# A change to a kernel

A Trainium2 kernel in raw Bass. Each change is traced through the code before it is run; then its result is given, and at the end why.

## The inputs

From the reference program:

~~~python
D_MODEL = 1024
BATCH = 1
SEQ = 512
DEPTH = 2
DEC_BATCH = 1
DEC_SEQ = 32
PAST_LEN = 256
CHUNK = 64
Q_BLOCK = 128
N_HEADS = 8
HEAD_DIM = 64
V_DIM = 2 * HEAD_DIM
ATTN_QK = N_HEADS * HEAD_DIM
ATTN_V = N_HEADS * V_DIM
D_LRU = D_MODEL
LRU_BLOCKS = 16
LRU_BW = D_LRU // LRU_BLOCKS
CONV_W = 4
LRU_C = 8.0
D_FF = 4 * D_MODEL
EPS = 1e-6
NEG = -1e30
IN_SIZES = (ATTN_QK, ATTN_QK, ATTN_QK, ATTN_QK, ATTN_V, D_LRU, D_LRU, D_MODEL, D_MODEL)
D_IN = 4 * ATTN_QK + ATTN_V + 2 * D_LRU + 2 * D_MODEL
kernel_name = "hybrid_diffattn_rglru_streaming_step"
_drawn_inputs = setup_inputs
def setup_inputs(seed: int = 0) -> dict:
    key = jax.random.key(seed)
    ks = jax.random.split(key, 32)
    f32 = jnp.float32
    nrm = lambda k, s, sc: jax.random.normal(k, s, f32) * sc
    gain = lambda k, s: 1.0 + 0.05 * jax.random.normal(k, s, f32)
    u = jax.random.uniform(ks[20], (DEPTH, D_LRU), f32, 0.9, 0.999)
    a_base = u ** (1.0 / LRU_C)
    lru_lambda = jnp.log(a_base) - jnp.log1p(-a_base)
    return {
        'x_prompt': nrm(ks[0], (BATCH, SEQ, D_MODEL), 1.0),
        'x_sample': nrm(ks[1], (DEC_BATCH, DEC_SEQ, D_MODEL), 1.0),
        'cache_k': nrm(ks[2], (DEPTH, DEC_BATCH, PAST_LEN, 2 * N_HEADS, HEAD_DIM), 1.0),
        'cache_v': nrm(ks[3], (DEPTH, DEC_BATCH, PAST_LEN, N_HEADS, V_DIM), 1.0),
        'state_conv': nrm(ks[4], (DEPTH, DEC_BATCH, CONV_W - 1, D_LRU), 1.0),
        'state_lru': nrm(ks[5], (DEPTH, DEC_BATCH, D_LRU), 0.5),
        'w_in': nrm(ks[6], (DEPTH, D_MODEL, D_IN), D_MODEL ** -0.5),
        'lambda_q1': nrm(ks[7], (DEPTH, HEAD_DIM), 0.1),
        'lambda_k1': nrm(ks[8], (DEPTH, HEAD_DIM), 0.1),
        'lambda_q2': nrm(ks[9], (DEPTH, HEAD_DIM), 0.1),
        'lambda_k2': nrm(ks[10], (DEPTH, HEAD_DIM), 0.1),
        'g_sub': gain(ks[11], (DEPTH, V_DIM)),
        'conv_w': nrm(ks[12], (DEPTH, CONV_W, D_LRU), CONV_W ** -0.5),
        'conv_b': nrm(ks[13], (DEPTH, D_LRU), 0.01),
        'w_rg': nrm(ks[14], (DEPTH, LRU_BLOCKS, LRU_BW, LRU_BW), LRU_BW ** -0.5),
        'b_rg': nrm(ks[15], (DEPTH, D_LRU), 0.01),
        'w_ig': nrm(ks[16], (DEPTH, LRU_BLOCKS, LRU_BW, LRU_BW), LRU_BW ** -0.5),
        'b_ig': nrm(ks[17], (DEPTH, D_LRU), 0.01),
        'lru_lambda': lru_lambda,
        'w_branch_attn': nrm(ks[18], (DEPTH, ATTN_V, D_MODEL), ATTN_V ** -0.5),
        'w_branch_lru': nrm(ks[19], (DEPTH, D_LRU, D_MODEL), D_LRU ** -0.5),
        'w_out': nrm(ks[21], (DEPTH, D_MODEL, D_MODEL), D_MODEL ** -0.5),
        'w_up': nrm(ks[22], (DEPTH, D_MODEL, D_FF), D_MODEL ** -0.5),
        'w_down': nrm(ks[23], (DEPTH, D_FF, D_MODEL), D_FF ** -0.5),
        'g_mix_pre': gain(ks[24], (DEPTH, D_MODEL)),
        'g_mix_post': gain(ks[25], (DEPTH, D_MODEL)),
        'g_mlp_pre': gain(ks[26], (DEPTH, D_MODEL)),
        'g_mlp_post': gain(ks[27], (DEPTH, D_MODEL)),
    }
def setup_inputs(seed=0):
    import zlib
    import numpy as np
    out = dict(_drawn_inputs(seed))
    spreads = {}
    factors = {'lambda_q2': 3.328, 'b_rg': 29.665, 'b_ig': 8.0}
    for name, (base, spread) in spreads.items():
        noise = np.random.default_rng([zlib.crc32(name.encode()), seed]).standard_normal(out[name].shape)
        drawn = base * np.exp(spread * noise) if base else spread * noise
        out[name] = __import__('jax').numpy.asarray(drawn.astype(out[name].dtype))
    for name, factor in factors.items():
        out[name] = (out[name] * factor).astype(out[name].dtype)
    return out
~~~

## The kernel

This version passes the check below. Parts that the changes do not touch are left out, as marked.

~~~python
import math
from contextlib import ExitStack
import concourse.bass as bass
from concourse import mybir
P = 128
ALU = mybir.AluOpType
ACT = mybir.ActivationFunctionType
F32 = mybir.dt.float32
F32R = mybir.dt.float32r
EPS = 1e-6
NHEAD = 8
HD = 64
# ... lines 13 to 15 left out
KT = 8
NS = 32
NP_ = 512
NT = NS + NP_
HT = NT // 2
# ... lines 21 to 31 left out
HW = (288, 256)
HC = (slice(0, 288), slice(288, 544))
# ... lines 34 to 40 left out
def need(eng, sem, value, first=False):
    if first or isinstance(value, int) and value <= 0:
        return
    eng.wait_ge(sem, value)
class TileNo:
    def __init__(self, value, slot, hi=None, held=None, deep=False, apart=0):
        self.value, self.slot, self.deep, self.apart = value, slot, deep, apart
        self.hi = (slot if deep else slot % 2) if hi is None else hi
        self.held = (0 if deep else value - 1) if held is None else held
# ... lines 50 to 55 left out
def hybrid_encoder(nc, A, out):
    DEPTH = A["w_in"].shape[0]
    with ExitStack() as ctx:
        base = (nc.sbuf_base + 31) // 32 * 32
        arena = {}
        def at(name, shape, dt, offset):
            size = 4
            for s in shape[1:]:
                size *= s
            assert offset + size <= nc.sbuf_usable_end, (name, offset + size)
            arena[name] = (offset, size)
            return nc.alloc_sbuf_tensor_at(name, shape, dt, offset=offset)
# ... lines 68 to 78 left out
        def sem(name):
            return ctx.enter_context(nc.semaphore(name))
        TILE = NT * 4
        X = sb("X", [P, KT, NT])
# ... lines 83 to 85 left out
        W_HI_AT = room(2 * KT * P * 4)
        S_AT = room(14592)
        w_hi = at("w_hi", [P, 5, KT, P], F32R, W_HI_AT)
# ... lines 89 to 94 left out
        gs = sb("gs", [P, 2])
        neg_lam = sb("neg_lam", [P, 2])
        eps_col = sb("eps_col", [P, 1])
        warm = sb("warm", [P, 1])
        rs_tok = sb("rs_tok", [P, 5])
        mx = sb("mx", [P, 2, 4])
        neg_mx = sb("neg_mx", [P, 2, 4])
        lsum = sb("lsum", [P, 2, 4])
        rl = sb("rl", [P, 2, 4])
        rl2 = sb("rl2", [P, 2, 2])
        rs = sb("rs", [P, NT])
        last = sb("last", [P, 2, 8, KT])
        w_gate = sb("w_gate", [P, 2, 2, P])
        T = sb("T", [P, 2, NT])
# ... lines 109 to 114 stand in the diff
        O = at("O", [P, KT, NT], F32, BIG)
        o_lo = at("o_lo", [P, KT, NT], F32R, BIG)
        h_sample = at("h_sample", [P, KT, 2, NS], F32R, BIG + 7 * TILE)
        L = at("L", [P, KT, NT], F32, BIG + KT * TILE)
        l_lo = at("l_lo", [P, KT, NT], F32R, BIG + KT * TILE)
        GA = at("GA", [P, KT, NT], F32, BIG + 2 * KT * TILE)
        m_lo = at("m_lo", [P, KT, NT], F32R, BIG + 2 * KT * TILE)
        qk_hi = at("qk_hi", [P, 4, NT], F32R, BIG + 3 * KT * TILE)
        qk_lo = at("qk_lo", [P, 4, NT], F32R, BIG + 3 * KT * TILE + 4 * TILE)
        GB = at("GB", [P, KT, NT], F32, BIG + 3 * KT * TILE)
# ... lines 125 to 130 stand in the diff
        pk_lo = at("pk_lo", [P, 2, PAST], F32R, V_AT + 12288)
        pv_hi = at("pv_hi", [P, 2, 2 * VD], F32R, V_AT + 14336)
        pv_lo = at("pv_lo", [P, 2, 2 * VD], F32R, V_AT + 16384)
        o_hi = at("o_hi", [P, KT, NT], F32R, V_AT)
        Y = at("Y", [P, KT, NT], F32, V_AT)
        s1 = at("s1", [P, 1792], F32, S_AT)
        s2 = at("s2", [P, 1024], F32, S_AT + 7168)
        pt_lo = at("pt_lo", [P, 1024], F32R, S_AT + 10496)
        stage = at("stage", [P, 2, 5, P], F32, S_AT + 4096)
        sq_o = at("sq_o", [P, NT], F32, S_AT + 9216)
        rr_end = at("rr_end", [P, NT], F32, S_AT + 9216 + TILE)
        R_AT = room(7 * 552 * 4)
# ... lines 143 to 150 left out
        acc_x = at("acc_x", [P, NT], F32, R_AT)
        acc_y = at("acc_y", [P, NT], F32, R_AT + 4576)
        sq = at("sq", [P, 2, NT], F32, R_AT + 4576 + TILE)
        rn = at("rn", [P, NT], F32, R_AT + 4576 + 3 * TILE)
        r2q = at("r2q", [P, NT], F32, R_AT + 4576 + 4 * TILE)
        x_in = at("x_in", [P, 5, KT * P], F32, BIG)
        rows = at("rows", [32, KT * P], F32, BIG + 5 * 4096)
        lq = at("lq", [P, 2, 4, HD], F32, BIG + 6 * 4096)
        lprod = at("lprod", [P, HD], F32, BIG + 7 * 4096)
        lsc = at("lsc", [P, 8, KT * 2], F32, BIG + 7 * 4096 + 256)
        gain_row = at("gain_row", [KT, P], F32, BIG + 7 * 4096 + 1024)
        y_out = at("y_out", [P, 5, 2, 512], F32, BIG)
        last_t = at("last_t", [P, P], F32, BIG + 5 * 4096)
        PJ = ctx.enter_context(nc.psum_tensor("PJ", [P, 2, 2, 512], F32))
        PX = ctx.enter_context(nc.psum_tensor("PX", [P, 4, 512], F32))
        w_landed = [sem(f"w_landed{i}") for i in range(WR + 1)]
        w_hi_ready, w_lo_ready, tile_done, evacuated = map(sem, ("w_hi_ready", "w_lo_ready", "tile_done", "evacuated"))
        x_landed = [sem(f"x_landed{g}") for g in range(5)]
        par_landed, lam_landed, gain_landed, gain_turned, gain_ready = map(sem, ("par_landed", "lam_landed", "gain_landed", "gain_turned", "gain_ready"))
        small_landed, x_in_act, x_in_dve = map(sem, ("small_landed", "x_in_act", "x_in_dve"))
        const_step, ident_ready = sem("const_step"), sem("ident_ready")
        lambda_chain, param_chain = sem("lambda_chain"), sem("param_chain")
        x_turned, par_turned, par_step, lam_step, lam_act = map(
            sem, ("x_turned", "par_turned", "par_step", "lam_step", "lam_act"))
        h_sample_ready = sem("h_sample_ready")
        h_hi_ready, h_lo_ready, x_squared, x_summed, x_ssq, x_rs = map(
            sem, ("h_hi_ready", "h_lo_ready", "x_squared", "x_summed", "x_ssq", "x_rs"))
        y_squared, y_summed, y_ssq, y_rs, y_scaled, x_new = map(
            sem, ("y_squared", "y_summed", "y_ssq", "y_rs", "y_scaled", "x_new"))
        half_done, half_evacuated, first_halves_out, xsq_ready, xsq_added = map(
            sem, ("half_done", "half_evacuated", "first_halves_out", "xsq_ready", "xsq_added"))
        rs_turned, rs_tok_ready = sem("rs_turned"), sem("rs_tok_ready")
        rs_tok_own, v_sample_low = sem("rs_tok_own"), sem("v_sample_low")
        qk_hi_ready, qk_lo_ready, k_turned, k_staged = map(sem, ("qk_hi_ready", "qk_lo_ready", "k_turned", "k_staged"))
        v_bank_done, v_hi_ready, v_lo_ready = sem("v_bank_done"), sem("v_hi_ready"), sem("v_lo_ready")
        stored = [sem("stored0"), sem("stored1")]
        v_stored = sem("v_stored")
        past_landed, past_turned, pk_hi_ready, pk_lo_ready, pv_hi_ready, pv_lo_ready = map(
            sem, ("past_landed", "past_turned", "pk_hi_ready", "pk_lo_ready", "pv_hi_ready", "pv_lo_ready"))
        bias_ready, scores_done, biased, max_ready, exp_done, norm_step, p_ready = map(
            sem, ("bias_ready", "scores_done", "biased", "max_ready", "exp_done", "norm_step", "p_ready"))
        p_turned, pt_hi_ready, pt_lo_ready, pv_done, o_placed = map(
            sem, ("p_turned", "pt_hi_ready", "pt_lo_ready", "pv_done", "o_placed"))
        o_squared, o_ssq, o_rs, o_normed, o_hi_ready, o_lo_ready = map(
            sem, ("o_squared", "o_ssq", "o_rs", "o_normed", "o_hi_ready", "o_lo_ready"))
        wg_zero, wg_landed, hist_ready, conv_first, conv_step, gates_done, lru_act, lru_step = map(
            sem, ("wg_zero", "wg_landed", "hist_ready", "conv_first", "conv_step", "gates_done", "lru_act", "lru_step"))
        gelu_done, ga_done, gb_done, l_hi_ready, l_lo_ready, b_scaled, m_hi_ready, m_lo_ready = map(
# ... lines 199 to 204 stand in the diff
        def own_wait(eng):
            eng.nop(nofuse=True)
        def out_bank(grp, half):
            if grp in (1, 2):
                return PX[:, 2, :] if (grp, half) == (1, 0) else PJ[:, 1, 0, :] if (grp, half) == (1, 1) else PX[:, 3 * half, :]
            if grp == 3:
                return PX[:, 1, :] if half == 0 else PJ[:, 1, 1, :]
            return PJ[:, 0, half, :]
        def raw(n):
            return first_raw[:] if n.slot == WR else w_raw[:, n.slot, :, :]
        def low(n):
            return first_lo if n.slot == WR else w_lo[:, n.slot, :, :]
        def mixer_tile(l, first, r, j):
            return TileNo(TL * l + first + 4 * r + j, j, deep=True, apart=2 * l + 1)
        def pair_tile(l, p, i):
# ... lines 220 to 224 left out
            hi = 2 if i == 5 else (i + p + (i > 5)) % 2
            return TileNo(n, i % WR, hi, n - (2 if i in (5, 6, 7) else 1), apart=2 * l + 1)
# ... lines 227 to 232 left out
        def mlp_tile(l, c, later, j):
            n = TL * l + (T_MLP + 32 * c) + later + j
            if isinstance(n, int) and n == TL * l + T_MLP:
                return TileNo(n, WR, WR, 0, deep=True, apart=2 * l + 1)
            return TileNo(n, j, deep=True, apart=2 * l + 2)
        def trio_bank(j, h):
            return PJ[:, j, h, 0:HW[h]] if j < 2 else PX[:, 2 + h, 0:HW[h]]
# ... lines 240 to 247 left out
        def halves(t):
            return t.rearrange("p (a b) -> p a b", a=2)
        def cols(g):
            return slice(0, P) if g == 0 else slice(NS + P * (g - 1), NS + P * g)
# ... lines 252 to 264 left out
        def turned_block(t, i, kt):
            qs = Q_ORDER[UNITS[t][0]]
            w, n = (NS, 3) if qs == 0 else (P, qs)
            return slice(w * (n * i + kt), w * (n * i + kt) + w)
        def wide_pt(p, u, lo):
            if u == 1:
                flat = (pt_lo if lo else pt_hi)[:]
            else:
                flat = (l_lo if lo else m_lo)[:, 2 * p:2 * p + 2, :].rearrange("p a b -> p (a b)")[:, 0:1024]
            return flat.rearrange("p (k c) -> p k c", k=4)
        def narrow_pt(lo):
            return (pt_lo if lo else pt_hi)[:, 0:768].rearrange("p (u c) -> p u c", u=2)
        def sample_pt(lo):
            return (pt_lo if lo else pt_hi)[:, 768:768 + 6 * NS]
        def pt_part(p, t, lo):
            qi, heads = UNITS[t]
            qs = Q_ORDER[qi]
            if qs == 0:
                return sample_pt(lo)
            if qs < 3:
                return narrow_pt(lo)[:, :, 0:P] if qs == 1 else narrow_pt(lo)[:, :, P:3 * P]
# ... lines 286 to 297 left out
        def proj(n):
            return PJ[:, n.slot % 2, :, 0:HT]
# ... lines 300 to 320 left out
        def _(sp):
# ... lines 322 to 326 left out
            def load(n, source):
                sp.wait_ge(tile_done, n.value - WR + 1)
# ... lines 329 to 381 left out
        def _(pool):
# ... lines 383 to 401 left out
            def load_gate_weights(l, p):
# ... lines 403 to 405 left out
                own_wait(pool)
# ... lines 407 to 411 left out
            def load_past(l, p):
# ... lines 413 to 421 left out
                own_wait(pool)
# ... lines 423 to 430 left out
            def add_squares(l, h):
                def add(k, by):
                    pool.tensor_tensor(Y[:, k:k + 2, HC[h]], Y[:, k:k + 2, HC[h]], Y[:, by:by + 2, HC[h]], ALU.add).then_inc(xsq_added, 1)
# ... lines 434 to 440 left out
            def sample_copies(l):
                pool.wait_ge(tile_done, TL * l + 1)
                pool.tensor_copy(h_sample[:, :, 0, :], h_hi[:, :, 0:NS])
                pool.tensor_copy(h_sample[:, :, 1, :], h_lo[:, :, 0:NS]).then_inc(h_sample_ready, 1)
            def store_k(l, p, m):
# ... lines 446 to 448 left out
                own_wait(pool)
# ... lines 450 to 452 left out
            def store_v(l, p):
                n = TL * l + 12 * p
                pool.wait_ge(evacuated, n + 5)
                own_wait(pool)
                pool.dma_start(out["prompt_v"][l, 0].rearrange("(g t) h d -> t g (h d)", t=P)[:, :, 256 * p:256 * p + 256],
                               v_rows_at(p)).then_inc(v_stored, 16)
                pool.wait_ge(evacuated, n + 6)
                own_wait(pool)
                pool.dma_start(out["sample_v"][l, 0].rearrange("t h d -> t (h d)")[:, 256 * p:256 * p + 256], v_sample_at(p)).then_inc(v_stored, 16)
            for l in range(DEPTH):
                for p in range(4):
# ... lines 464 to 470 left out
                    for i in range(4):
                        pool.wait_ge(qk_hi_ready, 4 * g + i + 1)
                        pool.tensor_tensor(qk_lo[:, i, :], T[:, i % 2, :], qk_hi[:, i, :].bitcast(F32), ALU.subtract).then_inc(qk_lo_ready, 1)
# ... lines 474 to 483 left out
                with pool.Fori(0, KT) as i:
                    pool.wait_ge(m_hi_ready, KT * l + i + 1)
                    own_wait(pool)
                    pool.tensor_tensor(m_lo[:, i, :], GB[:, i, :], m_hi[:, i, :].bitcast(F32), ALU.subtract).then_inc(m_lo_ready, 1)
                for c in range(2):
                    with pool.Fori(0, 4) as r:
                        for j in range(4):
                            i = 4 * r + j
                            pool.wait_ge(u_hi_ready, 32 * l + 16 * c + i + 1)
                            own_wait(pool)
                            pool.tensor_tensor(u_lo[:, i, :], T[:, j % 2, :], u_hi[:, i, :].bitcast(F32), ALU.subtract).then_inc(u_lo_ready, 1)
# ... lines 495 to 505 left out
        def _(pe):
# ... lines 507 to 511 left out
            def tile_in(n):
                pe.wait_ge(w_lo_ready, n.value + 1)
            def gemm(n, src, k0, buf, free, first=True, end=True, ks=range(KT), waits=None):
                if ks[0] == 0:
                    tile_in(n)
                    need(pe, evacuated, free)
                for k in ks:
                    if waits is not None:
                        pe.wait_ge(waits[0], waits[1] + k)
                    w = (w_hi[:, n.hi, k, :], low(n)[:, k, :])
                    for a, b in ((0, 0), (0, 1), (1, 0)):
                        for half in range(2):
                            mm = pe.matmul(PJ[:, buf, half, 0:HT], w[a], src[b][:, k0 + k, HT * half:HT * half + HT],
# ... lines 525 to 530 stand in the diff
                    w = (w_hi[:, n.hi, k, :], low(n)[:, k, :])
                    for a, b in ((0, 0), (0, 1), (1, 0)):
                        mm = pe.matmul(o, w[a], src[b][:, k0 + k, HC[h]], start=first and k == 0 and a + b == 0, stop=end and k == KT - 1 and a == 1)
                return mm
            def half_sum(bank, src, start=True, stop=True):
                return pe.matmul(PX[:, bank, 0:src.shape[-1]], ones[:], src, start=start, stop=stop)
            def x_sums(l, h, ks, added, start=True, stop=True):
                pe.wait_ge(xsq_added, 5 * l + 3 * h + added)
                for k in ks:
                    mm = half_sum(h, Y[:, k, HC[h]], start and k == ks[0], stop and k == ks[-1])
                if stop:
                    mm.then_inc(x_ssq, 1)
            def y_half_sum(l, s, h):
                pe.wait_ge(y_summed, sums(l, s) + ((7, 9) if s == 0 else (7, 8))[h])
                half_sum(h, acc_y[:, HC[h]]).then_inc(y_ssq, 1)
# ... lines 546 to 562 left out
            def trio(S, tiles):
                l = S // 2
                n, n1, n2 = tiles
                for h in range(2):
                    for k in range(KT):
                        if h == 0 and k == 0:
                            tile_in(n)
                            if S > 0:
                                pe.wait_ge(evacuated, n.value - 1)
                        pe.wait_ge(h_lo_ready, 16 * S + 8 * h + k + 1)
                        mm = half_gemm(n, H, 0, trio_bank(0, h), h, (k,))
                        if h == 1 and k == KT - 1:
                            mm.then_inc(tile_done, 1)
                        if k == 0 and S > 0:
                            if h == 0:
                                tile_in(n1)
                                pe.wait_ge(half_evacuated, 3 * ((S - 1) // 2) + (2 if S % 2 else 3))
                            else:
                                pe.wait_ge(evacuated, n.value)
                        elif k == 0 and h == 0:
                            tile_in(n1)
                        mm = half_gemm(n1, H, 0, trio_bank(1, h), h, (k,))
                        if k == KT - 1:
                            mm.then_inc(tile_done if h == 1 else half_trio, 1)
                        if h == 0 and k == 4:
                            tile_in(n2)
# ... lines 589 to 592 left out
                        if h == 1 or k >= 4:
                            mm = half_gemm(n2, H, 0, trio_bank(2, h), h, later)
                        if h == 1 and k == KT - 1:
                            mm.then_inc(tile_done, 1)
# ... lines 597 to 608 left out
            def fourth(S, n):
# ... lines 610 to 614 left out
                pe.wait_ge(evacuated, n.value - 1)
                half_gemm(n, H, 0, trio_bank(1, 1), 1, range(KT)).then_inc(tile_done, 1)
# ... lines 617 to 634 left out
            def turn_k(l, p, m):
                g = 4 * l + p
                n = TileNo(TL * l, 0) + 12 * p + 2 + m
                pe.wait_ge(evacuated, n.value + 1)
# ... lines 639 to 653 left out
            def v_groups(l, p, grps):
# ... lines 655 to 658 left out
                for grp in grps:
                    if grp == 1:
                        tile_in(n1)
                        pe.wait_ge(evacuated, n.value - (3 if p == 0 else 1))
                    if grp == 0:
                        if p == 0:
                            pe.wait_ge(h_sample_ready, l + 1)
                        pe.wait_ge(evacuated, n.value)
                    at_ = PJ[:, 1, 0, 0:256] if grp == 0 else PJ[:, 0, (grp - 1) // 2, 256 * ((grp - 1) % 2):][:, 0:256]
                    o = at_.rearrange("p (u c) -> p u c", u=2)
                    for k in range(KT):
                        w = (his[:, :, k, :], los[:, :, k, :])
                        if grp == 0:
                            both = h_sample[:, k, :, :].rearrange("p a t -> p (a t)")
# ... lines 673 to 682 left out
                    if grp == 0:
                        mm.then_inc(tile_done, 2)
            def scores(l, p, s):
# ... lines 686 to 691 left out
                need(pe, biased, 2 * sg, first=p + s == 0)
                QK = (qk_hi, qk_lo)
                PK = (pk_hi, pk_lo)
                R = (slice(0, HD), slice(HD, 2 * HD))
# ... lines 696 to 708 left out
            def turn_p(l, p, t):
# ... lines 710 to 713 left out
                need(pe, pt_lo_ready, NU * g + t, first=p + t == 0)
                if t == 0 and p > 0:
                    pe.wait_ge(o_rs, 4 * g - 1)
                if qs == 0:
                    own_wait(pe)
                for i, u in enumerate(heads):
                    src = s1_at(qi, u)
                    for kt in range(3 if qs == 0 else qs):
                        o = turned_block(t, i, kt)
                        if qs > 0:
                            mm = pe.transpose(PX[:, 2, o], src[:, P * kt:P * kt + P], ident[:])
                        elif kt < 2:
                            mm = pe.transpose(PX[:, 2, o], src[:, P * kt:P * kt + P], ident[0:NS, 0:NS])
                        else:
                            mm = pe.transpose(PX[0:NS, 2, o], src[:, PAST:NKS], ident[0:NS, 0:NS])
                mm.then_inc(p_turned, 1)
            def weigh_v(l, p, v):
# ... lines 731 to 735 left out
                need(pe, o_placed, NW * g + v, first=p + v == 0)
                V, PV = (v_hi, v_lo), (pv_hi, pv_lo)
                passes = ((0, 0), (0, 1), (1, 0))
                if v < 2:
                    for kt in range(4):
                        c = slice(0, 2 * P) if kt < 3 else slice(P, 2 * P)
# ... lines 742 to 748 left out
                                               narrow_pt(b)[:, u, (0, 2 * P)[kt]:(2 * P, 3 * P)[kt]], start=kt + a + b == 0, stop=kt == 1 and a == 1)
                else:
                    for u in range(2):
                        for kt in range(3):
                            o = turned_block(6, u, kt)
                            for a, b in passes:
                                if kt < 2:
                                    w, pt = PV[a][:, kt, VD * u:VD * u + VD], sample_pt(b)[:, o]
                                else:
                                    w, pt = V[a][0:NS, 0, u, :], sample_pt(b)[0:NS, o]
                                mm = pe.matmul(PX[:, 3, NS * u:NS * u + NS], w, pt, start=kt + a + b == 0, stop=kt == 2 and a == 1)
                mm.then_inc(pv_done, 1)
# ... lines 761 to 780 stand in the diff
                half_gemm(n, U_, 0, trio_bank(1, 0), 0, range(KT), end=False)
                tile_in(n1)
                half_gemm(n1, U_, 8, trio_bank(1, 0), 0, range(KT), first=False).then_inc(half_done, 1)
                half_gemm(n, U_, 0, trio_bank(1, 1), 1, range(0, 6), end=False)
                y_half_sum(l, 1, 0)
                half_gemm(n, U_, 0, trio_bank(1, 1), 1, range(6, 8), end=False).then_inc(tile_done, 1)
                half_gemm(n1, U_, 8, trio_bank(1, 1), 1, range(KT), first=False).then_inc(tile_done, 1)
            pe.wait_ge(ident_ready, 1)
            pe.wait_ge(x_landed[0], 16)
            for k in range(KT):
                mm = pe.transpose(PX[:, 0, NS * k:NS * k + NS], x_in[0:NS, 0, P * k:P * k + P], ident[0:NS, 0:NS])
            mm.then_inc(x_turned, 1)
            turn_x(1)
# ... lines 794 to 796 left out
            for l in range(DEPTH):
                for p in range(4):
# ... lines 799 to 807 left out
                    else:
                        gemm(n, H, 0, 0, n.value - 1)
                        weigh_v(l, p - 1, NW - 1)
                        turn_past(l, p)
                        gemm(n1, H, 0, 1, n.value)
                        pe.wait_ge(pk_lo_ready, g + 1)
                        gates(l, p - 1, 0)
                        gemm(n2, H, 0, 0, n.value + 1)
                        sub_ssq(l, p - 1, 0)
                        gemm(n3, H, 0, 1, n.value + 2, ks=range(0, 4))
                        turn_k(l, p, 0)
                        gemm(n3, H, 0, 1, n.value + 2, ks=range(4, 8))
# ... lines 820 to 835 left out
                    for j in range(12):
                        i = pair_tile(l, p, 6 + j // 2)
                        gemm(i, H, 0, i.slot % 2, i.value - 1, ks=range(4 * (j % 2), 4 * (j % 2) + 4))
# ... lines 839 to 845 left out
                for i in range(8):
                    n = gate_b_tile(l, i)
                    gemm(n, H, 0, n.slot % 2, n.value - 1)
# ... lines 849 to 860 left out
                for first, src, ready in ((T_WA, (o_hi, o_lo), o_lo_ready), (T_WL, (l_hi, l_lo), l_lo_ready)):
                    with pe.Fori(0, KT // 4) as r:
                        for j in range(4):
                            n = mixer_tile(l, first, r, j)
                            gemm(n, src, 0, j % 2, n.value - 1, waits=(ready, 8 * l + 1) if j == 0 else None)
                M = (m_hi, m_lo)
                for i in range(6):
                    n = out_tile(l, i)
                    gemm(n, M, 0, i % 2, n.value - 1, waits=(m_lo_ready, 8 * l + 1) if i == 0 else None)
                n, n1 = out_tile(l, 6), out_tile(l, 7)
                tile_in(n)
                pe.wait_ge(evacuated, n.value - 1)
                half_gemm(n, M, 0, trio_bank(0, 0), 0, range(KT)).then_inc(half_done, 1)
                tile_in(n1)
                pe.wait_ge(evacuated, n.value)
# ... lines 876 to 878 left out
                half_gemm(n, M, 0, trio_bank(0, 1), 1, range(4, 8)).then_inc(tile_done, 1)
                half_gemm(n1, M, 0, trio_bank(1, 1), 1, range(KT)).then_inc(tile_done, 1)
# ... lines 881 to 910 left out
        def _(act):
            def split_hi(n, first=False):
                act.wait_ge(w_landed[n.slot], n.landed())
                need(act, tile_done, n.held, first=first)
                act.activation(w_hi[:, n.hi, :, :], raw(n), ACT.Copy).then_inc(w_hi_ready, 1)
            def load_table(func):
                act.activation(warm[:], eps_col[:], func)
            def h_chunk(S, h, c):
# ... lines 919 to 924 left out
                for k in CHUNKS[c]:
                    act.activation(h_hi[:, k, HC[h]], X[:, k, HC[h]], ACT.Copy, scale=pre_gain(S, k)).then_inc(h_hi_ready, 1)
            def x_chunk_square(h, c):
                kk = slice(CHUNKS[c][0], CHUNKS[c][-1] + 1)
                act.activation(Y[:, kk, HC[h]], X[:, kk, HC[h]], ACT.Square).then_inc(xsq_ready, 1)
            def half_log(dst, ssq, value, done, h):
                act.wait_ge(ssq, value)
                act.activation(dst[:, HC[h]], PX[:, h, 0:HW[h]], ACT.Ln, scale=1.0 / (KT * P), bias=eps_col[:, 0:1]).then_inc(done, 1)
            def half_exp(dst, done, count, h):
                act.wait_ge(done, count)
                act.activation(dst[:, HC[h]], dst[:, HC[h]], ACT.Exp, scale=-0.5).then_inc(done, 1)
# ... lines 936 to 950 left out
            def mix_out(l, i, h=None):
# ... lines 952 to 954 left out
                else:
                    act.wait_ge(tile_done, n.value + 1)
# ... lines 957 to 961 left out
                if h is None:
                    act.activation(halves(to), proj(n), ACT.Square, scale=0.5).then_inc(y_squared, 1)
                    act.activation(halves(Y[:, i, :]), proj(n), ACT.Copy, scale=gain(l, i, R_GPOST)).then_inc(evacuated, 1)
                else:
                    o = trio_bank(n.slot % 2, h)
                    act.activation(to[:, HC[h]], o, ACT.Square, scale=0.5).then_inc(y_squared, 1)
                    act.activation(Y[:, i, HC[h]], o, ACT.Copy, scale=gain(l, i, R_GPOST)).then_inc(half_evacuated if h == 0 else evacuated, 1)
            def f_square(l, m, h=None):
# ... lines 970 to 977 left out
                act.activation(to[:, c], Y[:, m, c], ACT.Square).then_inc(y_squared, 1)
                act.activation(Y[:, m, c], Y[:, m, c], ACT.Copy, scale=gain(l, m, R_MPOST)).then_inc(f_gained, 1)
# ... lines 980 to 1008 left out
            def qk_split(l, p, i):
                g = 4 * l + p
                act.wait_ge(evacuated, TL * l + 12 * p + i + 1)
                act.activation(qk_hi[:, i, :], T[:, i % 2, :], ACT.Copy).then_inc(qk_hi_ready, 1)
# ... lines 1013 to 1020 left out
            def v_split(l, p):
                n = TL * l + 12 * p
                act.wait_ge(evacuated, n + 5)
                act.activation(v_hi[:, 1:5, :, :].rearrange("p g u c -> p g (u c)"), v_rows_at(p), ACT.Copy).then_inc(v_hi_ready, 1)
                act.wait_ge(evacuated, n + 6)
# ... lines 1026 to 1031 left out
            def exponents(l, p, s):
# ... lines 1033 to 1035 left out
                for u in range(2):
                    buf = s1_at(qi, u) if m == 0 else s2_at(qi, u)
# ... lines 1038 to 1063 left out
            def gelu(l, p, u):
                act.wait_ge(evacuated, TL * l + 12 * p + 8 + u + 1)
                act.wait_ge(v_stored, 32 * (4 * l + p + 1))
                act.activation(L[:, 2 * p + u, :], T[:, u, :], ACT.Gelu_apprx_tanh).then_inc(gelu_done, 1)
            def gate_a(l, p, u):
                act.wait_ge(evacuated, TL * l + 12 * p + 10 + u + 1)
                act.activation(GA[:, 2 * p + u, :], T[:, u, :], ACT.Tanh, scale=0.5).then_inc(ga_done, 1)
            def conv_start(l, p, u):
                g2 = 2 * (4 * l + p) + u
                f = 2 * p + u
                act.wait_ge(evacuated, TL * l + 12 * p + 6 + u + 1)
# ... lines 1075 to 1098 left out
            def sub_log(l, p, u):
# ... lines 1100 to 1102 left out
                act.activation(halves(rr(p)), PX[:, 2:4, 0:HT], ACT.Ln, scale=1.0 / VD, bias=eps_col[:, 0:1]).then_inc(o_rs, 1)
# ... lines 1104 to 1107 left out
            def up_four(l, c, r):
                first = isinstance(r, int) and c == 0
                for j in range(4):
# ... lines 1111 to 1115 left out
                    act.wait_ge(evacuated, n.value + 1)
                    act.activation(T[:, j % 2, :], T[:, j % 2, :], ACT.Square).then_inc(relu2_done, 1)
                    act.wait_ge(relu2_done, 16 * (2 * l + c) + i + 1)
                    if not isinstance(r, int):
                        own_wait(act)
                    act.activation(u_hi[:, i, :], T[:, j % 2, :], ACT.Copy).then_inc(u_hi_ready, 1)
# ... lines 1122 to 1180 left out
            for l in range(DEPTH):
# ... lines 1182 to 1241 left out
                for i in range(8):
# ... lines 1243 to 1255 left out
                    act.wait_ge(evacuated, n.value + 1)
                    act.activation(GB[:, i, :], T[:, i % 2, :], ACT.Tanh, scale=0.5).then_inc(gb_done, 1)
# ... lines 1258 to 1270 left out
                with act.Fori(0, KT // 4) as r:
                    for j in range(4):
                        n, i = mixer_tile(l, T_WA, r, j), 4 * r + j
                        split_hi(n + 2)
                        if j == 0:
                            act.wait_ge(tile_done, TL * l + T_WA)
                        act.wait_ge(lru_step, 12 * (8 * l + i + 1))
                        own_wait(act)
                        act.activation(l_hi[:, i, :], L[:, i, :], ACT.Copy).then_inc(l_hi_ready, 1)
                with act.Fori(0, KT // 4) as r:
                    for j in range(4):
# ... lines 1282 to 1284 left out
                        own_wait(act)
# ... lines 1286 to 1298 left out
                for c in range(2):
# ... lines 1300 to 1302 left out
                    if c == 0:
                        down_four(l, c, 0)
                        act.wait_ge(x_ssq, 3 * l + 3)
                        act.activation(halves(r2q[:]), PX[:, 0:2, 0:HT], ACT.Ln, scale=1.0 / (KT * P), bias=eps_col[:, 0:1]).then_inc(x_rs, 1)
# ... lines 1307 to 1328 left out
        def _(dve):
            def split_lo(n):
                dve.wait_ge(w_hi_ready, n.value + 1)
                dve.tensor_tensor(low(n)[:], raw(n), w_hi[:, n.hi, :, :].bitcast(F32), ALU.subtract).then_inc(w_lo_ready, 1)
            def h_rest(S, h, c):
                for k in CHUNKS[c]:
                    dve.wait_ge(h_hi_ready, 16 * S + 8 * h + k + 1)
                    dve.scalar_tensor_tensor(out=h_lo[:, k, HC[h]], in0=X[:, k, HC[h]], scalar=pre_gain(S, k),
                                             in1=h_hi[:, k, HC[h]].bitcast(F32), op0=ALU.mult, op1=ALU.subtract).then_inc(h_lo_ready, 1)
            def x_sum(l, k):
                if k > 0:
# ... lines 1340 to 1342 left out
                    dve.tensor_tensor(acc_x[:], acc_x[:], sq[:, k % 2, :], ALU.add).then_inc(x_summed, 1)
            def y_sum(l, s, t, c=slice(0, NT)):
# ... lines 1345 to 1347 left out
                dve.tensor_tensor(acc_y[:, c], acc_y[:, c], sq[:, t % 2, c], ALU.add).then_inc(y_summed, 1)
            def x_chunk(l, s, h, c):
# ... lines 1350 to 1359 left out
                dve.tensor_tensor(X[:, kk, HC[h]], X[:, kk, HC[h]], Y[:, kk, HC[h]], ALU.add).then_inc(x_new, 1)
# ... lines 1361 to 1390 left out
            def first_two_out(S):
# ... lines 1392 to 1406 left out
                for j in range(2):
                    dve.wait_ge(tile_done, n.value + j + 1)
                    if S % 2:
                        dve.tensor_scalar(T[:, j, HC[1]], trio_bank(j, 1), 0.0, None, ALU.max).then_inc(evacuated, 1)
                    else:
                        dve.tensor_tensor(T[:, j, HC[1]], trio_bank(j, 1), rs[:, HC[1]], ALU.mult).then_inc(evacuated, 1)
            def f_last(l, h):
# ... lines 1414 to 1416 left out
                else:
                    dve.wait_ge(tile_done, n.value + 1)
# ... lines 1419 to 1422 left out
                else:
                    i.then_inc(evacuated, 2)
                    dve.wait_ge(evacuated, n.value + 1)
                dve.tensor_tensor(Y[:, 7, HC[h]], Y[:, 7, HC[h]], r2q[:, HC[h]], ALU.mult).then_inc(f_scaled, 1)
            def times_rs(dst, n):
                dve.wait_ge(tile_done, n.value + 1)
                dve.tensor_tensor(halves(dst), proj(n), halves(rs[:]), ALU.mult).then_inc(evacuated, 1)
            def qk_tile(l, p, i):
# ... lines 1431 to 1438 left out
                else:
                    dve.wait_ge(tile_done, n.value + 1)
                    dve.tensor_tensor(T[:, i % 2, HC[0]], trio_bank(2 if i == 2 else 1, 0), rs[:, HC[0]], ALU.mult)
                    dve.tensor_tensor(T[:, i % 2, HC[1]], trio_bank(2 if i == 2 else 1, 1), rs[:, HC[1]], ALU.mult).then_inc(evacuated, 1)
            def v_rows(l, p, bank):
# ... lines 1444 to 1449 left out
                else:
                    dve.wait_ge(tile_done, TL * l + 12 * p + 6)
                    dve.tensor_scalar(v_sample_at(p), PJ[NS:2 * NS, 1, 0, 0:256], rs_tok[NS:2 * NS, 0:1], None, ALU.mult).then_inc(v_sample_low, 1)
# ... lines 1453 to 1455 left out
                if bank > 0:
                    i.then_inc(evacuated, 1)
# ... lines 1458 to 1465 left out
            def u_tile(l, p, u):
# ... lines 1467 to 1472 left out
                dve.wait_ge(tile_done, n.value + 1)
                dve.tensor_tensor(U[:, u, 3:3 + NS], PJ[:, n.slot % 2, 0, 0:NS], rs[:, 0:NS], ALU.mult)
                dve.tensor_tensor(U[:, u, 38:38 + HT - NS], PJ[:, n.slot % 2, 0, NS:HT], rs[:, NS:HT], ALU.mult)
                dve.tensor_tensor(U[:, u, 38 + HT - NS:38 + NP_], PJ[:, n.slot % 2, 1, 0:HT], rs[:, HT:NT], ALU.mult).then_inc(evacuated, 1)
# ... lines 1477 to 1489 left out
            def bias_max(l, p, s):
# ... lines 1491 to 1503 left out
                need(dve, p_ready, 10 * g + 2 * qi - 2 * (1 - m), first=p == 0 and s < 3)
                dve.wait_ge(scores_done, sg + 1)
                own_wait(dve)
                for u in range(2):
                    dve.tensor_tensor_reduce(out=s1_at(qi, u) if m == 0 else s2_at(qi, u), in0=PX[0:nr, u, 0:w],
                                             in1=bias_s[:, u, :] if nr == NS else bias_p[:, u, NP_ - w:NP_],
                                             scale=1.0, scalar=-3.0e38, op0=ALU.add, op1=ALU.max,
# ... lines 1511 to 1513 left out
            def combine(l, p, qi):
# ... lines 1515 to 1523 left out
                for u in range(2):
                    dve.wait_ge(norm_step, n + 3 + u)
                    dve.scalar_tensor_tensor(out=s1_at(qi, u), in0=s2_at(qi, u), scalar=rl2[0:nr, b, u:u + 1], in1=s1_at(qi, u),
                                             op0=ALU.mult, op1=ALU.add).then_inc(p_ready, 1)
# ... lines 1528 to 1535 left out
            def conv(l, p, u):
                g2, f = 2 * (4 * l + p) + u, 2 * p + u
                dve.wait_ge(conv_first, g2 + 1)
                for j in range(1, CW):
                    if j > 1:
                        dve.wait_ge(conv_step, 3 * g2 + j - 1)
                    dve.scalar_tensor_tensor(out=uc[:], in0=U[:, u, j:j + LW], scalar=gain(l, f, R_CW + j), in1=uc[:],
                                             op0=ALU.mult, op1=ALU.add).then_inc(conv_step, 1)
            def lru_a(l, p, u):
                g2 = 2 * (4 * l + p) + u
                need(dve, lru_step, 12 * g2, first=p + u == 0)
# ... lines 1547 to 1550 left out
                dve.scalar_tensor_tensor(out=tm[:], in0=tm[:], scalar=1.0, in1=tr[:], op0=ALU.add, op1=ALU.mult).then_inc(lru_step, 1)
                dve.scalar_tensor_tensor(out=ti[:], in0=ti[:], scalar=1.0, in1=uc[:], op0=ALU.add, op1=ALU.mult).then_inc(lru_step, 1)
            def lru_b(l, p, u):
# ... lines 1554 to 1558 left out
                dve.tensor_tensor_scan(tm[:, 0:NS], aa[:, 0:NS], ti[:, 0:NS], gain(l, f, R_SL), ALU.mult, ALU.add).then_inc(lru_step, 1)
                dve.tensor_tensor_scan(tm[:, PR:PR + NP_], aa[:, PR:PR + NP_], ti[:, PR:PR + NP_], 0.0, ALU.mult, ALU.add).then_inc(lru_step, 1)
# ... lines 1561 to 1563 left out
                dve.tensor_tensor(L[:, f, NS:NT], L[:, f, NS:NT], tm[:, PR:PR + NP_], ALU.mult).then_inc(lru_step, 1)
# ... lines 1565 to 1571 left out
                dve.wait_ge(o_rs, 2 * g2 + 2)
                dve.scalar_tensor_tensor(out=O[:, f, :], in0=O[:, f, :], scalar=gs[:, l:l + 1], in1=rr(p), op0=ALU.mult, op1=ALU.mult).then_inc(o_normed, 1)
            def up_four(l, c, r):
                first = isinstance(r, int) and c == 0
                for j in range(4):
                    n = mlp_tile(l, c, 4 * r, j)
                    if not first:
                        split_lo(n + 2)
                    if not (first and j < 2):
                        dve.wait_ge(u_lo_ready, 16 * (2 * l + c) + 4 * r + j - 1)
                        dve.wait_ge(tile_done, n.value + 1)
                        if first:
# ... lines 1584 to 1590 stand in the diff
                        for k in ((), (1,), (2, 3, 4), (5, 6, 7))[j]:
                            x_sum(l, k)
# ... lines 1593 to 1601 stand in the diff
                dve.tensor_tensor(Y[:, m, :], Y[:, m, :], r2q[:], ALU.mult).then_inc(f_scaled, 1)
            def down_four(l, c, r):
                for j in range(2):
                    m, n = 2 * r + j, mlp_tile(l, c, 16 + 4 * r, 2 * j)
                    for half in range(2):
# ... lines 1607 to 1617 stand in the diff
                            y_sum(l, 1, m - 1)
            def down_end(l):
                for half in range(2, 4):
                    split_lo(mlp_tile(l, 1, 28, half))
                if l < DEPTH - 1:
                    split_lo(pair_tile(l + 1, 0, 0))
                f_tile(l, 6)
                y_sum(l, 1, 5)
                if l < DEPTH - 1:
                    split_lo(pair_tile(l + 1, 0, 1))
                y_sum(l, 1, 6)
                f_last(l, 0)
                y_sum(l, 1, 7, HC[0])
# ... lines 1631 to 1690 left out
            for l in range(DEPTH):
                for j in range(2):
                    i = dve.tensor_tensor_reduce(out=lprod[:], in0=lq[:, l, 2 * j, :], in1=lq[:, l, 2 * j + 1, :], scale=1.0, scalar=0.0,
                                                 op0=ALU.mult, op1=ALU.add, accum_out=lsc[:, 6, 2 * l + j:2 * l + j + 1])
# ... lines 1695 to 1720 left out
            for l in range(DEPTH):
# ... lines 1722 to 1806 left out
                with dve.Fori(0, KT // 4) as r:
                    for j in range(4):
# ... lines 1809 to 1812 left out
                        dve.wait_ge(tile_done, n.value + 1)
                        dve.wait_ge(ga_done, 8 * (l + 1))
                        dve.scalar_tensor_tensor(out=halves(GA[:, i, :]), in0=halves(GA[:, i, :]), scalar=1.0, in1=proj(n),
                                                 op0=ALU.add, op1=ALU.mult).then_inc(evacuated, 1)
                with dve.Fori(0, KT // 4) as r:
                    for j in range(4):
                        n, i = mixer_tile(l, T_WL, r, j), 4 * r + j
                        split_lo(n + 2)
                        dve.wait_ge(tile_done, n.value + 1)
                        dve.wait_ge(gb_done, 8 * (l + 1))
                        dve.scalar_tensor_tensor(out=halves(GB[:, i, :]), in0=halves(GB[:, i, :]), scalar=1.0, in1=proj(n),
                                                 op0=ALU.add, op1=ALU.mult).then_inc(evacuated, 1)
                        dve.wait_ge(evacuated, n.value + 1)
                        dve.tensor_tensor(GB[:, i, :], GB[:, i, :], GA[:, i, :], ALU.add).then_inc(b_scaled, 1)
# ... lines 1827 to 1887 left out
~~~

## The check

Each version is built for the chip and then run in the instruction-level simulator with its race detector on. The run must end, and the outputs must be finite and agree with the reference within bounds. A version can fail by a data race, a semaphore race, a deadlock, NaN or inf, wrong values, a read of memory that it has not written, or a refusal by the build. The simulator fills memory that was never written with NaN and refuses most reads of bytes that still belong to an earlier tile.

## Change 1, to the kernel above

~~~diff
--- before.py
+++ after.py
@@ -109,6 +109,7 @@
         H_AT = room(2 * KT * TILE)
         h_hi = at("h_hi", [P, KT, NT], F32R, H_AT)
         h_lo = at("h_lo", [P, KT, NT], F32R, H_AT + KT * TILE)
+        h_both = at("h_both", [P, 2, KT, NT], F32R, H_AT)
         l_hi = at("l_hi", [P, KT, NT], F32R, H_AT)
         m_hi = at("m_hi", [P, KT, NT], F32R, H_AT + KT * TILE)
         BIG = room(4 * KT * TILE)
@@ -125,6 +126,7 @@
         u_hi = at("u_hi", [P, 16, NT], F32R, BIG)
         u_lo = at("u_lo", [P, 16, NT], F32R, BIG + 16 * TILE)
         V_AT = room(5 * 256 * 4 * 2 + 8192)
+        u_both = at("u_both", [P, 2, 16, NT], F32R, BIG)
         v_hi = at("v_hi", [P, 5, 2, VD], F32R, V_AT)
         v_lo = at("v_lo", [P, 5, 2, VD], F32R, V_AT + 5120)
         pk_hi = at("pk_hi", [P, 2, PAST], F32R, V_AT + 10240)
@@ -199,6 +201,7 @@
             sem, ("gelu_done", "ga_done", "gb_done", "l_hi_ready", "l_lo_ready", "b_scaled", "m_hi_ready", "m_lo_ready"))
         relu2_done, u_hi_ready, u_lo_ready, f_scaled = map(sem, ("relu2_done", "u_hi_ready", "u_lo_ready", "f_scaled"))
         f_gained, half_trio = sem("f_gained"), sem("half_trio")
+        parts_added, f_begun, f_added = map(sem, ("parts_added", "f_begun", "f_added"))
         out_turned, last_turned, last_placed, out_stored = map(sem, ("out_turned", "last_turned", "last_placed", "out_stored"))
         out_placed, out_placed_dve = sem("out_placed"), sem("out_placed_dve")
         last_stored = sem("last_stored")
@@ -525,6 +528,22 @@
                                            start=first and k == 0 and a + b == 0, stop=end and k == KT - 1 and a == 1)
                 if ks[-1] == KT - 1:
                     mm.then_inc(tile_done, 1)
+            def parts_gemm(n, src, k0, buf, free, first=True, end=True, waits=None):
+                hi, lo, both = src
+                tile_in(n)
+                need(pe, evacuated, free)
+                o, both_o = PJ[:, buf, 0, 0:HW[0]], PJ[:, buf, 1, :].rearrange("p (a c) -> p a c", a=2)
+                for k in range(KT):
+                    if waits is not None:
+                        pe.wait_ge(waits[0], waits[1] + k)
+                    begin, last_k = first and k == 0, end and k == KT - 1
+                    wh, wl = w_hi[:, n.hi, k, :], low(n)[:, k, :]
+                    pe.matmul(o, wh, hi[:, k0 + k, HC[0]], start=begin, stop=False)
+                    pe.matmul(both_o, wh, both[:, :, k0 + k, HC[1]], start=begin, stop=False)
+                    pe.matmul(o, wh, lo[:, k0 + k, HC[0]], start=False, stop=False)
+                    pe.matmul(both_o[:, 1, :], wl, hi[:, k0 + k, HC[1]], start=False, stop=last_k, skip_group_check=True)
+                    mm = pe.matmul(o, wl, hi[:, k0 + k, HC[0]], start=False, stop=last_k)
+                mm.then_inc(tile_done, 1)
             H = (h_hi, h_lo)
             def half_gemm(n, src, k0, o, h, ks, first=True, end=True):
                 for k in ks:
@@ -761,20 +780,20 @@
             def up_four(l, c, r):
                 for j in range(4):
                     n = mlp_tile(l, c, 4 * r, j)
-                    gemm(n, H, 0, j % 2, n.value - 2 if isinstance(r, int) and j == 0 else n.value - 1)
+                    parts_gemm(n, (h_hi, h_lo, h_both), 0, j % 2, n.value - 2 if isinstance(r, int) and j == 0 else n.value - 1)
             def down_four(l, c, r):
                 first = isinstance(r, int)
                 for j in range(4):
                     n = mlp_tile(l, c, 16 + 4 * r, j)
                     half, fresh = j % 2, first and j < 2
-                    gemm(n, (u_hi, u_lo), 8 * half, j // 2, (n.value - 1 if fresh else n.value - 2) if half == 0 else 0,
+                    parts_gemm(n, (u_hi, u_lo, u_both), 8 * half, j // 2, (n.value - 1 if fresh else n.value - 2) if half == 0 else 0,
                          first=half == 0, end=half == 1,
                          waits=(u_lo_ready, 16 * (2 * l + c) + 8 * half + 1) if fresh else None)
             def down_end(l):
                 U_ = (u_hi, u_lo)
                 for half in range(2):
                     n = mlp_tile(l, 1, 28, half)
-                    gemm(n, U_, 8 * half, 0, n.value - 2 if half == 0 else 0, first=half == 0, end=half == 1)
+                    parts_gemm(n, (u_hi, u_lo, u_both), 8 * half, 0, n.value - 2 if half == 0 else 0, first=half == 0, end=half == 1)
                 n, n1 = mlp_tile(l, 1, 28, 2), mlp_tile(l, 1, 28, 3)
                 tile_in(n)
                 pe.wait_ge(evacuated, n.value - 2)
@@ -1584,7 +1603,12 @@
                             dve.tensor_scalar(T[:, j % 2, HC[0]], trio_bank(2 if j == 2 else 1, 0), 0.0, None, ALU.max)
                             dve.tensor_scalar(T[:, j % 2, HC[1]], trio_bank(2 if j == 2 else 1, 1), 0.0, None, ALU.max).then_inc(evacuated, 1)
                         else:
-                            dve.tensor_scalar(halves(T[:, j % 2, :]), proj(n), 0.0, None, ALU.max).then_inc(evacuated, 1)
+                            dve.tensor_scalar(T[:, j % 2, HC[0]], PJ[:, j % 2, 0, 0:HW[0]], 0.0, None, ALU.max)
+                            dve.tensor_copy(T[:, j % 2, HC[1]], PJ[:, j % 2, 1, HW[1]:]).then_inc(parts_added, 1)
+                            dve.wait_ge(parts_added, 2 * (28 * l + 16 * c + 4 * r + j - 4) + 1)
+                            dve.tensor_tensor(T[:, j % 2, HC[1]], T[:, j % 2, HC[1]], PJ[:, j % 2, 1, 0:HW[1]], ALU.add).then_inc(parts_added, 1)
+                            dve.wait_ge(parts_added, 2 * (28 * l + 16 * c + 4 * r + j - 4) + 2)
+                            dve.tensor_scalar(T[:, j % 2, HC[1]], T[:, j % 2, HC[1]], 0.0, None, ALU.max).then_inc(evacuated, 1)
                     if first and j == 2:
                         split_lo(mlp_tile(l, 0, 4, 1))
                     if first:
@@ -1593,9 +1617,10 @@
             def f_tile(l, m):
                 n = mlp_tile(l, 1, 16 + 2 * m - 2 * (m % 2), 2 * (m % 2))
                 dve.wait_ge(tile_done, n.value + 2)
-                for half in range(2):
-                    cl = slice(HT * half, HT * half + HT)
-                    dve.tensor_tensor(Y[:, m, cl], Y[:, m, cl], PJ[:, m % 2, half, 0:HT], ALU.add).then_inc(evacuated, 1)
+                dve.tensor_tensor(Y[:, m, HC[1]], Y[:, m, HC[1]], PJ[:, m % 2, 1, 0:HW[1]], ALU.add).then_inc(f_added, 1)
+                dve.tensor_tensor(Y[:, m, HC[0]], Y[:, m, HC[0]], PJ[:, m % 2, 0, 0:HW[0]], ALU.add).then_inc(evacuated, 1)
+                dve.wait_ge(f_added, 7 * l + m + 1)
+                dve.tensor_tensor(Y[:, m, HC[1]], Y[:, m, HC[1]], PJ[:, m % 2, 1, HW[1]:], ALU.add).then_inc(evacuated, 1)
                 dve.wait_ge(evacuated, n.value + 2)
                 if m == 0:
                     dve.wait_ge(x_rs, 6 * l + 6)
@@ -1607,11 +1632,12 @@
                         split_lo(n + (half + 2))
                     if c == 0:
                         dve.wait_ge(tile_done, n.value + 2)
-                        for half in range(2):
-                            cl = slice(HT * half, HT * half + HT)
-                            if not isinstance(r, int) and half == 0:
-                                own_wait(dve)
-                            dve.tensor_copy(Y[:, m, cl], PJ[:, j, half, 0:HT]).then_inc(evacuated, 1)
+                        if not isinstance(r, int):
+                            own_wait(dve)
+                        dve.tensor_copy(Y[:, m, HC[1]], PJ[:, j, 1, 0:HW[1]]).then_inc(f_begun, 1)
+                        dve.tensor_copy(Y[:, m, HC[0]], PJ[:, j, 0, 0:HW[0]]).then_inc(evacuated, 1)
+                        dve.wait_ge(f_begun, 8 * l + 2 * r + j + 1)
+                        dve.tensor_tensor(Y[:, m, HC[1]], Y[:, m, HC[1]], PJ[:, j, 1, HW[1]:], ALU.add).then_inc(evacuated, 1)
                     else:
                         f_tile(l, m)
                         if m > 1:
~~~

### Trace

**Step 1. The hunks.**
- `h_both` [P,2,8,544] at `H_AT` names the bytes of `h_hi` and `h_lo`.
- `u_both` [P,2,16,544] at `BIG` names the bytes of `u_hi` and `u_lo`.
- New semaphores `parts_added`, `f_begun`, `f_added`.
- `parts_gemm`: bank `PJ[:, buf, 0]` takes 288 columns, and bank `PJ[:, buf, 1]` takes 2 x 256 columns.
- PE `up_four`, `down_four` and the first pair of `down_end` call it.
- DVE `up_four`: one evacuation becomes four instructions.
- `f_tile`: two adds become three, with `f_added`.
- DVE `down_four`, c = 0: two copies become copy, copy, add, with `f_begun`.

**Step 2. Aliases.** Do the two halves of the new names fall on the right bytes? `h_lo` sits at `H_AT + KT * TILE`, and the outer stride of `h_both` is 8 x 544 x 4 = `KT * TILE`. `u_lo` sits at `BIG + 16 * TILE`, and the outer stride of `u_both` is 16 x 544 x 4. `BIG` has `room(4 * KT * TILE)`, which is 32 TILE, and `u_both` ends exactly there. No space is added. The outer step is 4352 or 8704 elements, below the 16-bit limit the Trainium skill gives in "SBUF — State Buffer", and the step stays inside the tensor's own row. The partition is still dim 0.

**Step 3. The arithmetic.** Let bank 0 hold o and bank 1 hold the pair. For each k, o gets wh·hi, wh·lo and wl·hi over columns 0 to 287. Pair part 0 gets wh·hi, and part 1 gets wh·lo plus wl·hi, over columns 288 to 543. Part 0 plus part 1 is the old three-term sum. Widths are 288 and 512 fp32, each at most one bank.

**Step 4. Written bits.** Can a start wipe a partial sum? At k = 0 with `first`, one start goes to each bank: `o`, then `both_o`, which covers all 512 columns. The narrow `both_o[:, 1, :]` matmul has `start=False`, so it adds where the wide one has just set the bits. For the second half tile, `first=False` keeps both banks accumulating from k0 = 8. No second start reaches an open bank.

What of the stop? At the last k the wide matmul has `stop=False`, and only part 1 gets `stop=last_k`, with `skip_group_check=True`. The Trainium skill ("PSUM — Partial Sum Buffer") says the last flag has no observable effect on the chip. Whether the builder or simulator tracks part 0 as an open group is not settled by the printed lines. This stays a small residual risk.

**Step 5. PE waits, up projection.** `tile_in(n)` and `need(pe, evacuated, free)` come before the first matmul, as in `gemm`. `tile_done` rides on the last matmul (`o`), and matmuls complete in program order, so bank 1 is finished as well. For c = 1, r = 0, j = 0, free is n-2: the tiles through n-3, the last pair in buffer 0, are out. At j = 1, free is its own n-1, so the pair in buffer 1 is out. At r = 2, j = 0 free is n-1, so tiles through n-2, the previous user of buffer 0, are out.

**Step 6. PE waits, down projection.** At r = 0, j = 0, free is n-1 and tile n-2 (up tile 14, buffer 0) is out. At j = 2, free is n-2 and tile n-3 (up tile 15, buffer 1) is out. At r = 3, j = 0, free n-2 covers pair n-4, n-3. This needs exactly two increments of `evacuated` per pair, which Steps 9 and 10 count. The wide matmul reads lo sooner than the old pass order did. Could it precede `u_lo`? Its wait is `waits[1] + k`, which is base + 8·half + k + 1 on `u_lo_ready`, ahead of every matmul of that k. The `u_lo` subtract itself waits for `u_hi_ready`. By j = 2 all 16 are in. For h, the trio's `h_lo_ready` waits have already passed on PE.

**Step 7. DVE `up_four`, counts.** The index is 28l + 16c + 4r + j - 4. The `first` call goes through the trio banks for j = 2, 3, so counting begins at c = 0, r = 1: index 0, waits 1 and 2. A middle tile, r = 2, j = 1, has index 5: waits 11 and 12 after ten earlier increments. The last at c = 0 is index 11; c = 1, r = 0 has index 12; c = 1, r = 3, j = 3 has 27; layer 1 begins at 28. There are 12 + 16 = 28 tiles per layer, with two increments each. The loop bounds are left out, but the r = 0 split is visible in `isinstance(r, int)`.

**Step 8. DVE `up_four`, data.** T's part 1 is copied from `PJ[.., 256:]`. The add waits for it, and the max waits for the add, so each read after write on the Vector queue has its semaphore. The add has one PSUM input. The HC[0] max has no increment, but it precedes the incremented instruction on the in-order engine, and `parts_added` waits stand between them. `evacuated` rises once, on the final max, after both banks have been read; ACT squares T only after it. Could the early copy overwrite T while the pool reads it? For tile i the wait on `u_lo_ready` is 16(2l + c) + i - 1, so tile i-2, the last user of that T slot, is finished.

**Step 9. DVE `down_four`, c = 0.** `f_begun` rises once per m, eight per layer; the wait is 8l + 2r + j + 1 = 8l + m + 1. For m = 0 that is 1, for m = 5 it is 6, and for layer 1, m = 0 it is 9. `evacuated` rises on the HC[0] copy and on the final add: two per pair. Bank 1's last read carries the second, so PE cannot enter early.

Is a dynamic `Y[:, m, ..]` after a register wait without `own_wait` a problem? The T_WL loop has `dve.wait_ge(evacuated, n.value + 1)` directly before `GB[:, i, :]` with the same kind of operands. The first copy keeps its `own_wait`.

**Step 10. `f_tile`.** m runs over 0 to 6, since `f_last` takes 7, so `f_added` counts 7l + m + 1: 1 for m = 0, 7 for m = 6, 8 for layer 1. The HC[1] add with part 0 precedes, the wait follows, then part 1 is added. Two `evacuated` increments precede the kept wait n + 2, so the `r2q` multiply sees all 544 columns. The Y written at c = 0 was signalled by `evacuated`, which PE awaited before the `tile_done` that `f_tile` waits on.

**Step 11. `down_end`.** The first pair uses buffer 0. The following half gemms go to buffer 1 with `evacuated` at n-2 = base + 28, so m = 5 is out. They keep the 288/256 layout without a pair, and `f_last` is not edited. The next layer's trio starts on buffer 0, whose m = 6 increments come before its threshold.

**Step 12. Weighing.** Column splits, counts and bank releases close. The riskiest new access is the DVE read of part 1 at `PJ[.., HW[1]:]`, closed by `mm.then_inc(tile_done, 1)` after the last matmul and, in `f_tile` and `down_four`, by the second `evacuated` increment on that read. The remaining doubt is a group check over the unstopped part 0. The forecast is that the version should pass.

Verdict before the run: it passes the check (chance of passing: 85 in 100).

### Result

The version read memory that it had not written, or went out of bounds.

~~~text
RuntimeError: Attempt to read data for sbuf tensor h_both_75 (id: 32) accessed memory that's potentially conflicting with
  - h_hi_73 (line 67, 
~~~

## Trying a fix

The message refuses a read through `h_both_75` (id 32) because its bytes conflict with `h_hi_73`; line 67 is the allocation in `at`, and the text is cut there. Step 2 proved that the addresses agree, but `at` makes each name a tensor of its own. `h_chunk` writes `h_hi`, `h_rest` writes `h_lo`, then `parts_gemm` reads `both[:, :, k0 + k, HC[1]]` through `h_both`, which wrote none of those bytes. The two added `at` calls set this off; `u_both` has the same slip. Writers and readers must share one tensor. Splitting the wide matmul would give up the change, so the old names become slices of the pair tensors. The `u` writes with a register index address `u_both` directly, because no printed line indexes a slice by register.

~~~diff
--- before.py
+++ after.py
@@ -108,7 +108,7 @@
         T = sb("T", [P, 2, NT])
         H_AT = room(2 * KT * TILE)
-        h_hi = at("h_hi", [P, KT, NT], F32R, H_AT)
-        h_lo = at("h_lo", [P, KT, NT], F32R, H_AT + KT * TILE)
         h_both = at("h_both", [P, 2, KT, NT], F32R, H_AT)
+        h_hi = h_both[:, 0, :, :]
+        h_lo = h_both[:, 1, :, :]
         l_hi = at("l_hi", [P, KT, NT], F32R, H_AT)
         m_hi = at("m_hi", [P, KT, NT], F32R, H_AT + KT * TILE)
@@ -124,8 +124,8 @@
         qk_lo = at("qk_lo", [P, 4, NT], F32R, BIG + 3 * KT * TILE + 4 * TILE)
         GB = at("GB", [P, KT, NT], F32, BIG + 3 * KT * TILE)
-        u_hi = at("u_hi", [P, 16, NT], F32R, BIG)
-        u_lo = at("u_lo", [P, 16, NT], F32R, BIG + 16 * TILE)
+        u_both = at("u_both", [P, 2, 16, NT], F32R, BIG)
+        u_hi = u_both[:, 0, :, :]
+        u_lo = u_both[:, 1, :, :]
         V_AT = room(5 * 256 * 4 * 2 + 8192)
-        u_both = at("u_both", [P, 2, 16, NT], F32R, BIG)
         v_hi = at("v_hi", [P, 5, 2, VD], F32R, V_AT)
         v_lo = at("v_lo", [P, 5, 2, VD], F32R, V_AT + 5120)
@@ -495,5 +495,5 @@
                             pool.wait_ge(u_hi_ready, 32 * l + 16 * c + i + 1)
                             own_wait(pool)
-                            pool.tensor_tensor(u_lo[:, i, :], T[:, j % 2, :], u_hi[:, i, :].bitcast(F32), ALU.subtract).then_inc(u_lo_ready, 1)
+                            pool.tensor_tensor(u_both[:, 1, i, :], T[:, j % 2, :], u_both[:, 0, i, :].bitcast(F32), ALU.subtract).then_inc(u_lo_ready, 1)
             pool.wait_ge(stored[0], 32 * 4 * DEPTH)
             pool.wait_ge(stored[1], 32 * 4 * DEPTH)
@@ -1138,5 +1138,5 @@
                     if not isinstance(r, int):
                         own_wait(act)
-                    act.activation(u_hi[:, i, :], T[:, j % 2, :], ACT.Copy).then_inc(u_hi_ready, 1)
+                    act.activation(u_both[:, 0, i, :], T[:, j % 2, :], ACT.Copy).then_inc(u_hi_ready, 1)
                     if first:
                         for k in ((), (0, 1, 2), (3, 4, 5), (6, 7))[j]:
~~~

Every printed write of the four parts now goes through the tensor that the wide matmul reads, at unchanged addresses, so the refusal should go. Indexing a slice again has a precedent in `low(n)[:, k, :]`. No semaphore count or space total changes. The risks are a left-out line that needs a tensor handle or an arena entry, and the group check over part 0, which never gets a stop. The version should more likely pass than fail. Chance of passing: 77 in 100.

The patched version stopped with an error in the simulator.

~~~text
RuntimeError: Attempt to read from psum tensor PJ but that data is in the middle of an accumulation group. 
~~~

### A second try, on top of the first

The first fault is gone: the reads through `h_both` now run, and the fault it hid shows, the unstopped group left as a doubt in Step 4 and outside the first patch. The message refuses a read of `PJ` inside an accumulation group; its printed text names no bank. In `parts_gemm` bank 0 is closed by the last `o` matmul. In bank 1 the wide matmul starts all 512 columns but has `stop=False` at every k; only the narrow one, on part 1 and with `skip_group_check=True`, has `stop=last_k`. Part 0 therefore never closes before `up_four` reads it. The wide matmul can carry the stop. At the last k the narrow one moves ahead of it, so that nothing is added after the close. All callers share this function.

~~~diff
--- before.py
+++ after.py
@@ -540,7 +540,10 @@
                     wh, wl = w_hi[:, n.hi, k, :], low(n)[:, k, :]
                     pe.matmul(o, wh, hi[:, k0 + k, HC[0]], start=begin, stop=False)
-                    pe.matmul(both_o, wh, both[:, :, k0 + k, HC[1]], start=begin, stop=False)
+                    if last_k:
+                        pe.matmul(both_o[:, 1, :], wl, hi[:, k0 + k, HC[1]], start=False, stop=False, skip_group_check=True)
+                    pe.matmul(both_o, wh, both[:, :, k0 + k, HC[1]], start=begin, stop=last_k)
                     pe.matmul(o, wh, lo[:, k0 + k, HC[0]], start=False, stop=False)
-                    pe.matmul(both_o[:, 1, :], wl, hi[:, k0 + k, HC[1]], start=False, stop=last_k, skip_group_check=True)
+                    if not last_k:
+                        pe.matmul(both_o[:, 1, :], wl, hi[:, k0 + k, HC[1]], start=False, stop=False, skip_group_check=True)
                     mm = pe.matmul(o, wl, hi[:, k0 + k, HC[0]], start=False, stop=last_k)
                 mm.then_inc(tile_done, 1)
~~~

The wide matmul now closes every column it started, and it is the last write to bank 1, so both parts can be read. The start at k = 0 still precedes the narrow matmul, since the last k is 7. The terms are the same up to the order of addition, and `tile_done` stays on the last `o` matmul. What remains is a fault in the evacuation counts or a race that the early stops hid. Chance of passing: 86 in 100.

The patched version passed the check.

The run confirms the pair: one tensor under both names, and a wide matmul that closes all 512 columns last; the patched version was not run on a chip. Both refusals are gone, and no check was switched off beyond the `skip_group_check=True` that the change already had. The patches satisfy the simulator's bookkeeping: the chip would do the same work, apart from the order of those last additions, so they quiet the check and mend no fault that a chip is shown to meet. Addresses, waits and products stay; bank 1 adds its last two terms in another order. No run tested the direct `u_both` writes, or the moved narrow matmul, apart from the rest.

## Why change 1 failed

Two rules decide the case. The first message gives the first: the simulator refuses a read through one tensor of bytes that conflict with another tensor allocated over them. The check text states the like for bytes that still belong to an earlier tile. The kernel already overlaid tensors (`l_hi` on `h_hi`), but its printed lines read each under the name that wrote it.

The second run gives the other rule: the simulator refuses a read of PSUM data while its accumulation group is open. In the kernel before the change, every group in `gemm` and `half_gemm` with `end=True` closed with `stop` on a matmul over the same columns that the start had covered. The wide and narrow pair broke that match, and the only stop in bank 1 was on the narrow matmul, with `skip_group_check=True`. The run does not tell whether a narrow stop with `skip_group_check=True` closes even its own part.

On a chip neither fault would likely do harm. The outer stride 8 x 544 x 4 equals `KT * TILE`, and the trio's waits on `h_lo_ready`, which follows `h_hi_ready`, precede the read. The Trainium skill ("PSUM — Partial Sum Buffer") gives the last-matmul flag no observable effect, and DVE reads after `tile_done`.

The trace in hindsight. Step 2 went wrong. It closed the alias on addresses alone and never asked which instruction writes under the name `h_both`. The printed code has none with `h_both` or `u_both` as its output. With the stated refusal of bytes that belong to an earlier tile, that was enough to foresee the first failure. Step 6 looked at the same operand and checked semaphore order, which was sound.

Step 4 did see what lay behind the second fault, that in bank 1 the wide matmul has no stop and only the narrow one gets it, with `skip_group_check=True`, but weighed it as "a small residual risk" because the chip ignores the flag. The check is run in a simulator, so the chip's indifference could not settle it. The run refused a read of `PJ` inside an accumulation group. Giving the wide matmul the stop, as the last write to its bank, would have removed the doubt before any run.

The recounted numbers in Steps 5, 7, 9, 10 and 11 hold, and the patched version passes with them unchanged. Step 12 called the DVE read of part 1 the riskiest new access and kept the group check as the only remaining doubt; it missed the name.

To carry over. When a change adds a second fixed-offset allocation over live buffers so that one operand spans both, check that the instructions that write those bytes and the one that reads them go through the same tensor. Matching addresses and semaphores do not satisfy this simulator, while views of one allocation do. When matmuls of different widths share a group, see that every started column is closed by a stop before it is read, even where the chip ignores that flag. Letting the matmul that covers all of them come last and carry the stop is the way that passed here.
